# A change to a kernel

A Trainium2 kernel in raw Bass. Each change is traced through the code before it is run; then its result is given, and at the end why.

## The inputs

From the reference program:

~~~python
D_MODEL = 1024
BATCH = 1
SEQ = 2048
DEPTH = 1
DEC_BATCH = 1
DEC_SEQ = 64
PAST_LEN = 4096
CHUNK = 64
D_MIX = D_MODEL
ATTN_HEADS = 8
ATTN_KV_HEADS = 2
HEAD_DIM = 64
ATTN_GROUP = ATTN_HEADS // ATTN_KV_HEADS
ATTN_DIM = ATTN_HEADS * HEAD_DIM
KV_DIM = ATTN_KV_HEADS * HEAD_DIM
WINDOW = 128
GLA_HEADS = 4
GLA_DK = 32
GLA_DV = 64
GLA_KDIM = GLA_HEADS * GLA_DK
GLA_VDIM = GLA_HEADS * GLA_DV
GLA_LOWRANK = 16
GLA_TAU = 16.0
CONV_DIM = D_MIX - ATTN_DIM - GLA_VDIM
CONV_WIDTH = 31
NORM_EPS = 1e-6
NEG_INF = -1e30
IN_SPLITS = (ATTN_DIM, KV_DIM, KV_DIM, ATTN_DIM,
             GLA_KDIM, GLA_KDIM, GLA_VDIM, GLA_VDIM, GLA_LOWRANK,
             CONV_DIM, CONV_DIM, CONV_DIM)
IN_COLS = 2832
kernel_name = 'hybrid_streaming_encoder_step'
_drawn_inputs = setup_inputs
def setup_inputs(seed: int = 0) -> dict:
    key = jax.random.key(seed)
    ks = jax.random.split(key, 24)
    f32 = jnp.float32
    nrm = lambda k, shape, scale: jax.random.normal(k, shape, f32) * scale
    win_rows = min(WINDOW, PAST_LEN)
    return {
        'x_prompt': nrm(ks[0], (BATCH, SEQ, D_MODEL), 1.0),
        'x_sample': nrm(ks[1], (DEC_BATCH, DEC_SEQ, D_MODEL), 1.0),
        'cache_k': nrm(ks[2], (DEPTH, DEC_BATCH, win_rows, ATTN_KV_HEADS, HEAD_DIM), 1.0),
        'cache_v': nrm(ks[3], (DEPTH, DEC_BATCH, win_rows, ATTN_KV_HEADS, HEAD_DIM), 0.5),
        'state_gla': nrm(ks[4], (DEPTH, DEC_BATCH, GLA_HEADS, GLA_DK, GLA_DV), 0.5),
        'state_conv': nrm(ks[5], (DEPTH, DEC_BATCH, CONV_WIDTH - 1, CONV_DIM), 0.5),
        'norm_gain': 1.0 + nrm(ks[6], (DEPTH, D_MODEL), 0.05),
        'w_in': nrm(ks[7], (DEPTH, D_MODEL, IN_COLS), D_MODEL ** -0.5),
        'q_norm_gain': 1.0 + nrm(ks[8], (DEPTH, HEAD_DIM), 0.05),
        'k_norm_gain': 1.0 + nrm(ks[9], (DEPTH, HEAD_DIM), 0.05),
        'attn_sinks': nrm(ks[10], (DEPTH, ATTN_HEADS), 0.5),
        'gla_w_gate_up': nrm(ks[11], (DEPTH, GLA_LOWRANK, GLA_KDIM), GLA_LOWRANK ** -0.5),
        'gla_b_gate': nrm(ks[12], (DEPTH, GLA_KDIM), 0.1),
        'gla_norm_gain': 1.0 + nrm(ks[13], (DEPTH, GLA_DV), 0.05),
        'conv_w': nrm(ks[14], (DEPTH, CONV_WIDTH, CONV_DIM), CONV_WIDTH ** -0.5),
        'conv_b': nrm(ks[15], (DEPTH, CONV_DIM), 0.02),
        'conv_ln_gain': 1.0 + nrm(ks[16], (DEPTH, CONV_DIM), 0.05),
        'conv_ln_bias': nrm(ks[17], (DEPTH, CONV_DIM), 0.02),
        'conv_w_pw': nrm(ks[18], (DEPTH, CONV_DIM, CONV_DIM), CONV_DIM ** -0.5),
        'conv_b_pw': nrm(ks[19], (DEPTH, CONV_DIM), 0.02),
        'w_out': nrm(ks[20], (DEPTH, D_MIX, D_MODEL), D_MIX ** -0.5),
    }
def setup_inputs(seed=0):
    import zlib
    import numpy as np
    out = dict(_drawn_inputs(seed))
    spreads = {}
    factors = {'q_norm_gain': 23.857,
     'attn_sinks': 57.84,
     'gla_norm_gain': 3.987,
     'conv_b': 8.0,
     'conv_ln_gain': 5.26,
     'conv_ln_bias': 28.061,
     'conv_b_pw': 8.0}
    for name, (base, spread) in spreads.items():
        noise = np.random.default_rng([zlib.crc32(name.encode()), seed]).standard_normal(out[name].shape)
        drawn = base * np.exp(spread * noise) if base else spread * noise
        out[name] = __import__('jax').numpy.asarray(drawn.astype(out[name].dtype))
    for name, factor in factors.items():
        out[name] = (out[name] * factor).astype(out[name].dtype)
    return out
~~~

## The kernel

This version passes the check below. Parts that the changes do not touch are left out, as marked.

~~~python
from contextlib import ExitStack
import numpy as np
import concourse.bass as bass
from concourse import mybir
ALU = mybir.AluOpType
ACT = mybir.ActivationFunctionType
AX = mybir.AxisListType
F32 = mybir.dt.float32
F32R = mybir.dt.float32r
BF16 = mybir.dt.bfloat16
U16 = mybir.dt.uint16
U32 = mybir.dt.uint32
P = 128
D = 1024
KT = D // P
SEQ = 2048
DEC = 64
CHUNK = 64
TILES = SEQ // P + 1
LAST = TILES - 1
HEADS, KVH, HD = 8, 2, 64
# ... lines 22 to 25 left out
CD = 256
CJ = CD // P
# ... lines 28 to 30 left out
PAIRS = HEADS // 2
BAND = 3 * CHUNK
# ... lines 33 to 39 left out
NB = SEQ // 256
WIDE = 256 + DEC
END = NB
# ... lines 43 to 47 left out
OPENING = (0, 1)
# ... lines 49 to 64 left out
class Tile:
# ... lines 66 to 73 left out
    def real(self):
        return not self.fixed or 0 <= self.n < TILES
# ... lines 76 to 85 left out
def groups_before(b):
    return 0 if b <= 0 else b + 1
def tiles(b):
    return [i for _, _, _, own in groups(b) for i in own]
# ... lines 90 to 104 left out
SLOT = slots()
# ... lines 106 to 130 left out
W_OUT = KT * sum(WIDTH_B[:3])
W_COLS = W_OUT + 4 * D
def build(nc, ins, consts, x_T, outs):
# ... lines 134 to 139 left out
    def sb(name, shape, dt=F32, ctx=es):
        return ctx.enter_context(nc.sbuf_tensor(name, shape, dt))
    def sem(name):
        return es.enter_context(nc.semaphore(name))
    with es:
# ... lines 145 to 168 left out
        bias = sb("bias", [P, PAIRS, BAND], BF16, ea)
# ... lines 170 to 216 left out
        ybg, ybc = [sb(f"yb{s}", [P, CJ, 2 * WIDE], F32R) for s in ("g", "c")]
# ... lines 218 to 248 left out
        cl = sb("cl", [P, CJ, WIDE])
        cth = sb("cth", [P, CJ, WIDE])
# ... lines 251 to 257 left out
        wpw = part("wpw").rearrange("p (j n) -> p j n", n=CD)
        convw = part("convw").rearrange("p (j n) -> p j n", n=CW)
        convp = part("convp").rearrange("p (j n) -> p j n", n=CJ)
        uh = part("uh").rearrange("p (j n) -> p j n", n=HIST)
        T = [es.enter_context(nc.psum_tensor(f"T{i}", [P, 512], F32)) for i in range(3)]
        J = [es.enter_context(nc.psum_tensor(f"J{i}", [P, 512], F32)) for i in range(3)]
        S = [es.enter_context(nc.psum_tensor(f"S{i}", [P, 512], F32)) for i in range(2)]
# ... lines 265 to 287 left out
        A, B = Pass("a", CHUNKS_A, (0, 1, 2)), Pass("b", CHUNKS_B, (0, 1, 2, 3))
# ... lines 289 to 311 left out
        slot_done = sem("projection_or_output_done")
# ... lines 313 to 333 left out
        cnT_psum, cl_ready, cth_ready, cs_ready = (sem("cnT_psum"), sem("ln_affine_ready"), sem("conv_tanh"),
                                                  sem("conv_silu"))
        pw_psum, yc_ready, yc_hi, yc_lo = sem("pw_psum"), sem("conv_y_ready"), sem("conv_y_hi"), sem("conv_y_lo")
# ... lines 337 to 366 left out
        def split_hi(ps, a, b):
            for n, (part, k, what, col, width) in list(enumerate(ps.pieces))[a:b]:
# ... lines 369 to 377 left out
                scale = gain[:, k:k + 1] if part == "in" else 1.0
                nc.scalar.activation(weights(col, width)[0], stage(stage_of(ps, n))[:, 0:width], ACT.Copy,
                                     scale=scale).then_inc(ps.whi, 1)
        def split_lo(ps, a, b):
            for n, (part, k, what, col, width) in list(enumerate(ps.pieces))[a:b]:
                nc.vector.wait_ge(ps.whi, n + 1)
                src = stage(stage_of(ps, n))[:, 0:width]
                hi, lo = weights(col, width)
# ... lines 386 to 388 left out
                else:
                    nc.vector.tensor_tensor(lo, src, f(hi), ALU.subtract).then_inc(ps.wlo, 1)
# ... lines 391 to 408 left out
        def load_x_tokens(t):
            need(nc.sync, x_squared, t.n)
            src, rows = x_rows(io["x_prompt"], io["x_sample"], t)
            nc.sync.dma_start(xtok[0:rows, :], src).then_inc(x_token, 16)
            if t.n == LAST:
                nc.sync.dma_start(xtok[DEC:P, :], src).then_inc(x_token, 16)
        def load_x(t):
            need(nc.sync, x_stored[t.par], 16 * t.half)
            src, rows = (xT_s[:, :, :], DEC) if t.n == LAST else (xT_p[t.n], P)
            nc.sync.dma_start(xraw[t.par][:, :, 0:rows], src).then_inc(A.x_loaded[t.par], 16)
# ... lines 419 to 426 left out
        def load_pair(b):
# ... lines 428 to 433 left out
            else:
                nc.sync.wait_ge(slot_done, last_of_x(b - 1) + 1)
# ... lines 436 to 443 left out
        def split_pair_hi(b, i):
# ... lines 445 to 448 left out
            if b == 1:
                nc.scalar.wait_ge(slot_done, last_of_x(0) + 1)
            cols = pair_cols(b, i)
            nc.scalar.activation(xbh[:, :, cols], raw_pair(b)[:, :, cols], ACT.Copy).then_inc(xb_hi, 1)
        def split_pair_lo(b, i):
            nc.vector.wait_ge(xb_hi, tile_no(b, i) + 1)
            cols = pair_cols(b, i)
            nc.vector.tensor_tensor(xbl[:, :, cols], raw_pair(b)[:, :, cols], f(xbh[:, :, cols]), ALU.subtract).then_inc(
                xb_lo, 1)
        def split_pair_lo_too(b, i):
            nc.gpsimd.wait_ge(xb_hi, tile_no(b, i) + 1)
            cols = pair_cols(b, i)
            nc.gpsimd.tensor_tensor(xbl[:, :, cols], raw_pair(b)[:, :, cols], f(xbh[:, :, cols]), ALU.subtract).then_inc(
                xb_lo, 1)
        def out_rows(b, i, cols=slice(0, D)):
            if i == 2:
                return slice(0, DEC), ys[0, 0:DEC, cols]
            return slice(0, P), yp[0, (2 * b + i) * P:(2 * b + i + 1) * P, cols]
        def load_res_b(b, i):
            n = tile_no(b, i)
            need(nc.sync, B.out_stored[n % 2], 32 * (n // 2))
            rows, src = out_rows(b, i)
            nc.sync.dma_start(res[n % 2][rows, :], src).then_inc(B.res_loaded[n % 2], 16)
        def load_res_end(i):
            rows, src = out_rows(NB - 1, i)
            nc.sync.dma_start(res_end[i], src).then_inc(res_end_loaded[i], 16)
# ... lines 475 to 486 left out
        def load_res(ps, t):
# ... lines 488 to 490 left out
            if ps is A:
                src, rows = x_rows(io["x_prompt"], io["x_sample"], t)
            else:
                src, rows = x_rows(yp, ys, t)
            nc.sync.dma_start(res[t.par][0:rows, :], src).then_inc(ps.res_loaded[t.par], 16)
# ... lines 496 to 508 left out
        def norm_rinv(t):
            col = slice(t.n, t.n + 1)
            nc.gpsimd.wait_ge(x_squared, t.n + 1)
            nc.gpsimd.tensor_tensor(msum[:, col], ssum[:, col], eps_d[:, :], ALU.add).then_inc(x_mean, 1)
# ... lines 513 to 521 left out
        def take_rinv(t):
            nc.scalar.wait_ge(rb_psum, t.n + 1)
            need(nc.scalar, x_normed, t.n)
            nc.scalar.activation(rb[:, :], T[1][:, 0:P], ACT.Copy).then_inc(rb_taken, 1)
        def norm_x(t):
            nc.gpsimd.wait_ge(rb_taken, t.n + 1)
            nc.gpsimd.wait_ge(x_lo, t.n + 2)
            nc.gpsimd.tensor_tensor(xraw[t.par][:, :, :], xraw[t.par][:, :, :],
                                    rb[:, :].unsqueeze(1).to_broadcast([P, KT, P]), ALU.mult).then_inc(x_normed, 1)
        def split_x_hi(t):
# ... lines 532 to 534 left out
            nc.scalar.activation(xhi[t.par][:, :, 0:n], xraw[t.par][:, :, 0:n], ACT.Copy).then_inc(x_hi, 1)
        def split_first_hi(i):
# ... lines 537 to 541 left out
            nc.scalar.activation(xhi[0][:, ks, :], xraw[0][:, ks, :], ACT.Copy).then_inc(x_hi, 1)
# ... lines 543 to 553 left out
        def evacuate(t, c, dst, bank):
            nc.scalar.wait_ge(A.projected[c], t.n + 1)
            nc.scalar.wait_ge(x_rinv, t.n + 1)
            if t.n == LAST:
# ... lines 558 to 560 left out
                nc.scalar.activation(dst[0:DEC, :], bank[0:DEC, :], ACT.Copy,
                                     scale=rinv[0:DEC, t.n:t.n + 1]).then_inc(A.taken[c], 1)
# ... lines 563 to 578 left out
        def project(ps, t, c, bank, half=None):
# ... lines 580 to 590 left out
            if low_last:
                for k in ks:
                    hi, lo = weights(base + k * width, width)
# ... lines 594 to 597 left out
            for k in ks:
                hi, lo = weights((k * width,) if c == 3 else base + k * width, width)
# ... lines 600 to 611 left out
        def output(ps, t, h, bank):
# ... lines 613 to 616 left out
            for k in range(4):
                col = W_OUT + k * D + h * 512
                hi, lo = weights(col, 512)
# ... lines 620 to 683 left out
        def _(sp):
# ... lines 685 to 748 left out
            for b in range(NB + 1):
# ... lines 750 to 765 left out
                if b == NB - 1:
                    sp.wait_ge(slot_done, SLOT["gq", b, 0] + 1)
# ... lines 768 to 788 left out
        def _(pool):
# ... lines 790 to 792 left out
            def qk_rinv(n):
                pool.wait_ge(n_step, 4 * n.n + 2)
                nc.gpsimd.tensor_tensor(qms[:, :], qss[:, :], eps_h[:, 0:10], ALU.add).then_inc(n_mean, 1)
                pool.wait_ge(n_mean, n.n + 1)
                nc.gpsimd.tensor_tensor(qr[:, :], qms[:, :], mhalf[:, 0:10], ALU.pow).then_inc(n_rinv, 1)
            def body_a(t):
# ... lines 799 to 801 left out
                if t.n == -1:
                    norm_x(B0)
# ... lines 804 to 807 left out
                if t.real():
# ... lines 809 to 816 left out
                    elif (t + 2).real():
                        pool.wait_ge(x_wide, t.n + 3)
                    else:
                        pool.wait_ge(n_rinv, t.n + 1)
                        pool.wait_ge(x_normed, TILES)
# ... lines 822 to 827 stand in the diff
                if n.real() and n.n > 0:
                    qk_rinv(n)
                if t.n == 0:
# ... lines 831 to 837 stand in the diff
            nc.gpsimd.memset(stp[:, :], 0.0).then_inc(zeros_b, 1)
            nc.gpsimd.memset(asb[:, :, :, :], 0.0).then_inc(zeros_b, 1)
            nc.gpsimd.memset(qbd[:, :, :], 0.0).then_inc(zeros_b, 1)
# ... lines 841 to 865 left out
            def gate(b, n):
# ... lines 867 to 871 left out
                nc.gpsimd.tensor_tensor(dst, dst, graw[n % 2][:, 0:w], ALU.add).then_inc(gate_done, 1)
# ... lines 873 to 891 left out
        def _(act):
            act.wait_ge(first_consts, 16)
            def glu_tanh(b, j):
                n = SLOT["cgl", b, j]
                act.wait_ge(slot_done, n + 1)
                need(act, u_ready, 2 * b + j)
                nc.scalar.activation(th[:, 0:width(b)], bank_of("cgl", b, j)[:, 0:width(b)], ACT.Tanh, scale=0.5).then_inc(
                    th_ready, 1)
            def body_a(t):
# ... lines 901 to 923 left out
                if t.real():
                    act.wait_ge(qk_psum, 2 * t.n + 1)
                    cs = slice(0, len(chunks_of(t)))
                    for i in range(2):
                        nc.scalar.activation(qT[half_rows(i), :, cs, i, :],
                                             T[2][half_rows(i), :].rearrange("p (h c q) -> p h c q", c=2, q=CHUNK)[:, :, cs, :],
                                             ACT.Copy).then_inc(qk_hi, 1)
# ... lines 931 to 1009 left out
                if t.real():
# ... lines 1011 to 1017 left out
                    for u in own_units(t, P_ACT):
                        nc.scalar.activation(unit(u), unit(u), ACT.Copy,
                                             scale=rden[:, u:u + 1]).then_inc(p_ready[1], 1)
# ... lines 1021 to 1046 left out
            def y_hi_half(t, g):
# ... lines 1048 to 1050 left out
                nc.scalar.activation(yhi[:, 2 * g:2 * g + 2, 0:n], osum[:, 2 * g:2 * g + 2, 0:n],
                                     ACT.Copy).then_inc(A.y_hi, 1)
            def key_hi(cols, slots):
                for g in range(KVH):
                    for o in range(2):
                        dst = kT[half_rows(o), g, o, slots, :]
                        nc.scalar.activation(dst, T[0][half_rows(g), cols].unsqueeze(1).to_broadcast([HD, dst.shape[1], P]),
                                             ACT.Copy).then_inc(qk_hi, 1)
            def cache_v_hi():
                nc.scalar.activation(vcat[1][:, :, 0:HD], ckv[:, 1, :].rearrange("p (h d) -> p h d", d=HD),
                                     ACT.Copy).then_inc(cv_hi, 1)
# ... lines 1062 to 1070 left out
            def take_v(b, i):
                n = SLOT["gv", b, i]
                act.wait_ge(slot_done, n + 1)
# ... lines 1074 to 1076 left out
                src, dst = (slice(DEC, P), slice(0, DEC)) if i == 2 else (slice(0, P), slice(0, P))
                nc.scalar.activation(glr1[dst, i, 0:LR], bank_of("gv", b, i)[src, 0:LR], ACT.Copy).then_inc(gv_taken, 1)
                nc.scalar.activation(gvt[dst, i, :], bank_of("gv", b, i)[src, LR:LR + 256], ACT.Copy).then_inc(gv_taken, 1)
            def first_tap(b):
                frames = UB - HIST if b == 0 else 256
                act.wait_ge(params_ready, 2 + CJ * b)
# ... lines 1083 to 1085 left out
                for j in range(CJ):
                    nc.scalar.activation(acc[:, j, 0:frames], ub[b % 2][:, j, 0:frames], ACT.Identity,
                                         scale=cwh[:, j, 0:1], bias=convp[:, 0, j:j + 1]).then_inc(params_ready, 1)
            def take_gate(b, n):
# ... lines 1090 to 1092 left out
                act.wait_ge(slot_done, m + 1)
# ... lines 1094 to 1099 left out
                nc.scalar.activation(dst, bank_of("gg" if n < 2 else "cg", b, n % 2)[:, 0:w], ACT.Tanh, scale=0.5).then_inc(gate_raw, 1)
            def take_lowrank(b):
# ... lines 1102 to 1104 left out
                nc.scalar.activation(glrT[0:LR + 1, 0:width(b)], T[0][0:LR + 1, 0:width(b)], ACT.Copy).then_inc(lr_T, 1)
            def log_decay(b):
# ... lines 1107 to 1110 left out
                nc.scalar.activation(ez[:, 0:w], ez[:, 0:w], ACT.Ln, bias=1.0).then_inc(z_ln, 1)
            def decays(b):
# ... lines 1113 to 1115 left out
                for c in range(w // CHUNK):
                    nc.scalar.activation(e2[:, c * CHUNK:(c + 1) * CHUNK], bb[:, c * CHUNK:(c + 1) * CHUNK], ACT.Exp,
                                         scale=-1.0, bias=bb[:, (c + 1) * CHUNK - 1:(c + 1) * CHUNK])
# ... lines 1119 to 1121 left out
            def take_kend(b):
                act.wait_ge(kT_psum, b + 1)
                need(act, su_psum, tile_no(b, 0))
                last = nc.scalar.activation(ke[:, 0:2, :], T[0][:, 0:256].rearrange("p (i n) -> p i n", n=P), ACT.Copy)
                if b == 0:
                    last = nc.scalar.activation(ke[0:DEC, 2, :], T[0][0:DEC, 256:384], ACT.Copy)
                last.then_inc(ke_taken, 1)
            def q_blocks(b):
                act.wait_ge(q_ready, b + 1)
                need(act, a_psum, tile_no(b, 0))
                for h in range(GH):
                    rows = slice(h * GK, (h + 1) * GK)
                    last = nc.scalar.activation(qbd[rows, h, 0:width(b)], qt[rows, 0:width(b)], ACT.Copy)
                last.then_inc(qbd_ready, 1)
            def conv_silu(g):
                gi, off, w, own = g
                if gi == 0:
                    act.wait_ge(consts_b, N_CONSTS_B)
# ... lines 1140 to 1145 stand in the diff
                act.wait_ge(cl_ready, 2 * gi + 2)
                nc.scalar.activation(cth[:, :, off:off + w], cl[:, :, off:off + w], ACT.Tanh, scale=0.5).then_inc(
                    cth_ready, 1)
            def ln_scale(g):
                gi, _, w, own = g
                rows = slice(0, min(w, P))
                bank = T[2] if own == (2,) else S[0]
                act.wait_ge(ln_r, gi + 1)
                act.wait_ge(yg_lo, gi + 1)
                for n, i in enumerate(own):
                    last = nc.scalar.activation(cn[rows, i, :], bank[rows, 256 * n:256 * n + 256], ACT.Identity,
                                                scale=rs[rows, i:i + 1], bias=nmr[rows, i:i + 1])
# ... lines 1158 to 1163 stand in the diff
                    act.wait_ge(B.wlo, OUT_HI + STAGES if dst is ybg else len(B.pieces))
                    act.wait_ge(A.out_psum, 2 * TILES)
                else:
                    act.wait_ge(slot_done, SLOT["out", b - 1, 2 * tiles(b - 1)[-1] + 1] + 1)
                nc.scalar.activation(dst[:, :, off:off + w], src, ACT.Copy, scale=scale).then_inc(done, 1)
# ... lines 1169 to 1192 left out
            def take_rest(h):
                act.wait_ge(A.out_psum, 2 * LAST + h + 1)
                nc.scalar.activation(spare(h), bank_of("outa", LAST, h)[DEC:P, :], ACT.Copy).then_inc(o_low, 1)
            def take_rest_b(h):
                act.wait_ge(slot_done, SLOT["out", 0, 4 + h] + 1)
# ... lines 1198 to 1200 left out
                nc.scalar.activation(gvt[0:DEC, 2, :], bank[DEC:P, 256:512], ACT.Copy).then_inc(o_low, 1)
# ... lines 1202 to 1270 left out
        def _(dve):
# ... lines 1272 to 1277 left out
            def glu(b, j):
                n = SLOT["cv", b, j]
                dve.wait_ge(slot_done, n + 1)
# ... lines 1281 to 1284 left out
                nc.vector.scalar_tensor_tensor(ub[b % 2][:, j, U0:U0 + 256], th[:, 0:256], 1.0, bank_of("cv", b, j)[:, 0:256],
                                               ALU.add, ALU.mult).then_inc(u_ready, 1)
# ... lines 1287 to 1295 left out
            def y_sum(t, g):
                dve.wait_ge(o_low, 2 * t.n + g + 1)
                cs, n = len(chunks_of(t)), tokens(t)
                for e in range(2):
                    pick = lambda b: b[:, 0:256 * cs].rearrange("p (c j e q) -> p e c j q", c=cs, j=2,
                                                                q=CHUNK)[:, e, :, :, :]
                    nc.vector.tensor_tensor(
                        osum[half_rows(e), 2 * g:2 * g + 2, 0:n].rearrange("p j (c q) -> p c j q", q=CHUNK),
                        pick(S[g][0:HD, :]), pick(olo[:, :]), ALU.add).then_inc(o_sum, 1)
            def y_gate(t, g):
                n = tokens(t)
                dve.wait_ge(o_sum, 4 * t.n + 2 * g + 2)
                nc.vector.scalar_tensor_tensor(osum[:, 2 * g:2 * g + 2, 0:n], osum[:, 2 * g:2 * g + 2, 0:n], 0.5,
                                               gth[:, 256 * g:256 * g + 256].rearrange("p (j n) -> p j n", n=P)[:, :, 0:n],
                                               ALU.mult, ALU.mult).then_inc(y_gated, 1)
# ... lines 1311 to 1317 left out
            def qk_square(t):
# ... lines 1319 to 1325 left out
                nc.vector.tensor_reduce(qss[:, :], qkn[:, :].rearrange("p (h d) -> p h d", d=HD), AX.X,
                                        ALU.add).then_inc(n_step, 1)
            def body_a(t):
                t1, t2 = t + 1, t + 2
                def scores_max(n):
                    for c in chunks_of(t):
                        u = 2 * n + c
                        cols = slice((2 - c) * CHUNK if t.n == 0 else 0, BAND)
                        nc.vector.tensor_tensor_reduce(
                            out=unit(u)[:, cols], in0=S[n % 2][:, c * BAND:(c + 1) * BAND][:, cols],
                            in1=bias[:, n, cols], scale=1.0, scalar=sinks[:, n:n + 1],
                            op0=ALU.add, op1=ALU.max, accum_out=mx[:, u:u + 1]).then_inc(s_max, 1)
                def scores_neg(n):
                    nc.vector.tensor_scalar(nmx[:, 2 * n:2 * n + 2], mx[:, 2 * n:2 * n + 2], -1.0, None,
                                            ALU.mult).then_inc(s_neg, 1)
                if t.n == 2:
                    dve.wait_ge(ident_loaded, 16 * 3)
                    nc.vector.tensor_tensor(heads(ckv[:, 0, :]), heads(ckv[:, 0, :]),
# ... lines 1344 to 1350 stand in the diff
                    dve.wait_ge(cv_hi, 1)
                    nc.vector.tensor_tensor(vcat[1][:, :, HD:P], heads(ckv[:, 1, :]),
                                            f(vcat[1][:, :, 0:HD]), ALU.subtract).then_inc(cv_lo, 1)
# ... lines 1354 to 1368 left out
                if t.real():
# ... lines 1370 to 1409 left out
                if t.real():
# ... lines 1411 to 1422 left out
                    nc.vector.tensor_tensor(by_pair(sdif), sinks[:, 0:PAIRS].unsqueeze(2).to_broadcast([P, PAIRS, 2]),
                                            by_pair(nmx), ALU.add).then_inc(s_diff, 1)
# ... lines 1425 to 1439 left out
                if t.real():
                    dve.wait_ge(s_exp, 4 * t.n + 4)
                    dve.wait_ge(s_esink, t.n + 1)
                    nc.vector.tensor_tensor(den[:, :], esum[:, :], esink[:, :], ALU.add).then_inc(s_den, 1)
# ... lines 1444 to 1453 left out
                def pT_lo(g):
                    dve.wait_ge(pt_hi, 4 * t.n + 1 + g * (1 + len(chunks_of(t))))
                    cols = slice(0, 256 * len(chunks_of(t)))
                    nc.vector.tensor_tensor(ptlo[:, g, cols], T[2 * g][:, cols], f(pthi[:, g, cols]),
                                            ALU.subtract).then_inc(pt_lo, 1)
# ... lines 1459 to 1470 left out
                if t1.real():
# ... lines 1472 to 1486 left out
                if t.n == LAST:
                    split_lo(B, 3 * STAGES, 4 * STAGES)
                if t.n > 0 and t.n < TILES:
# ... lines 1490 to 1505 stand in the diff
                    split_lo(B, 4 * STAGES, 5 * STAGES)
            over_tiles(dve, body_a)
            def history(b):
                if b == 0:
                    nc.vector.memset(ub[0][:, :, 0:HIST], 0.0)
                    nc.vector.tensor_scalar(ub[0][:, :, U1 - HIST:U1], uh[:, :, :], 2.0, None, ALU.mult).then_inc(
                        hist_ready, 1)
                else:
                    nc.vector.tensor_copy(ub[b % 2][:, :, 0:HIST], ub[(b - 1) % 2][:, :, 256:U0 + 256]).then_inc(
                        hist_ready, 1)
            def tap_order(b):
                lead = CONV_LEAD if b == NB - 1 else 0
                return [(tap, j) for j in range(CJ) for tap in range(lead)] + [
                    (tap, j) for tap in range(lead, CW) for j in range(CJ)]
            def conv(b, a, e):
                frames = UB - HIST if b == 0 else 256
                base = conv_steps(b)
                by_act = CJ if b == 0 else 0
                order = tap_order(b)
                for n in range(max(a, by_act), e):
                    tap, j = order[n]
                    src = ub[b % 2][:, j, tap:tap + frames]
                    w = cwh[:, j, tap:tap + 1]
                    if tap == 0:
                        dve.wait_ge(u_ready, 2 * b + (j + 1 if b == NB - 1 else 2))
                        if j == 0:
                            dve.wait_ge(hist_ready, b + 1)
                            dve.wait_ge(cT_psum, groups_before(b))
                        nc.vector.tensor_scalar(acc[:, j, 0:frames], src, w, convp[:, 0, j:j + 1], ALU.mult,
                                                ALU.add).then_inc(conv_step, 1)
                        continue
                    if tap == 1 and b == 0:
                        dve.wait_ge(params_ready, 2 + CJ * b + j + 1)
                    else:
                        dve.wait_ge(conv_step, base + order.index((tap - 1, j)) + 1 - by_act)
                    nc.vector.scalar_tensor_tensor(acc[:, j, 0:frames], src, w, acc[:, j, 0:frames], ALU.mult,
                                                   ALU.add).then_inc(conv_step, 1)
# ... lines 1543 to 1547 left out
            def o_sums(g):
# ... lines 1549 to 1551 left out
                nc.vector.tensor_reduce(oss[rows, own[0] * GH:own[-1] * GH + GH],
                                        on[rows, own[0]:own[-1] + 1, :].rearrange("p i (h d) -> p (i h) d", d=GV), AX.X,
                                        ALU.add).then_inc(go_ss, 1)
            def o_means(g):
# ... lines 1556 to 1560 left out
                nc.vector.tensor_scalar(oms[rows, cols], oss[rows, cols], GV * EPS, None, ALU.add).then_inc(go_ms, 1)
            def o_norm(g):
                gi, _, w, own = g
                rows = slice(0, min(w, P))
                n = len(own) * GH
                bank = T[0] if own == (2,) else S[1]
                dve.wait_ge(go_r, gi + 1)
                nc.vector.tensor_tensor(
                    on[rows, own[0]:own[-1] + 1, :].rearrange("p i (h d) -> p (i h) d", d=GV),
                    bank[rows, 0:256 * len(own)].rearrange("p (h d) -> p h d", d=GV),
                    orr[rows, own[0] * GH:own[0] * GH + n].unsqueeze(2).to_broadcast([rows.stop, n, GV]),
                    ALU.mult).then_inc(go_n, 1)
            def y_gla(g):
                gi, off, w, own = g
                b = max(gi - 1, 0)
                dve.wait_ge(oT_psum, gi + 1)
                dve.wait_ge(gate_done, 4 * b + 2)
                nc.vector.scalar_tensor_tensor(on_y(g), T[1 if gi == END else 2][:, :].rearrange("p (j n) -> p j n", n=256)[:, :, 0:w],
                                               glagain[:, 0:1], ggate[:, :, off:off + w], ALU.mult, ALU.mult).then_inc(
# ... lines 1580 to 1586 stand in the diff
            def ln_stats(g):
                gi, _, w, own = g
                rows = slice(0, min(w, P))
                dve.wait_ge(cT_psum, gi + 1)
                for n, i in enumerate(own):
                    last = nc.vector.bn_stats(bst[rows, i, :], (T[2] if own == (2,) else S[0])[rows, 256 * n:256 * n + 256])
# ... lines 1593 to 1600 left out
                nc.vector.tensor_scalar(mve[rows, own[0]:own[-1] + 1], mv[rows, own[0]:own[-1] + 1, 1], EPS, None,
                                        ALU.add).then_inc(bn_step, 1)
            def ln_scale_end(g):
                gi, _, w, own = g
                rows = slice(0, min(w, P))
                bank = T[2] if own == (2,) else S[0]
                dve.wait_ge(ln_r, gi + 1)
                need(dve, yg_lo, gi if gi == END else gi + 1)
                for n, i in enumerate(own):
                    last = nc.vector.tensor_scalar(cn_of(g, i)[rows, :], bank[rows, 256 * n:256 * n + 256], mv[rows, i, 0:1],
                                                   rs[rows, i:i + 1], ALU.subtract, ALU.mult)
# ... lines 1612 to 1630 stand in the diff
                nc.vector.tensor_scalar(zm[:, 0:w], T[1][:, 0:w], 0.0, 0.0625, ALU.min, ALU.mult).then_inc(z_parts, 1)
                dve.wait_ge(z_parts, 2 * b + 1)
                nc.vector.scalar_tensor_tensor(ez[:, 0:w], zm[:, 0:w], 32.0, T[1][:, 0:w], ALU.mult,
                                               ALU.subtract).then_inc(z_parts, 1)
            def decay_sums(b):
                w = width(b)
                dve.wait_ge(z_ln, b + 1)
                nc.vector.scalar_tensor_tensor(zm[:, 0:w], ez[:, 0:w], -0.0625, zm[:, 0:w], ALU.mult,
                                               ALU.add).then_inc(la_ready, 1)
                dve.wait_ge(la_ready, b + 1)
                nc.vector.tensor_tensor_scan(bb[:, 0:w], reset[:, 0:w], zm[:, 0:w], 0.0, ALU.mult, ALU.add).then_inc(
                    cum_ready, 1)
            def k_scaled(b):
                n = SLOT["gk", b, 0]
                dve.wait_ge(slot_done, n + 1)
# ... lines 1646 to 1662 left out
            def q_scaled(b):
                n = SLOT["gq", b, 0]
                w = width(b)
                dve.wait_ge(slot_done, n + 1)
# ... lines 1667 to 1686 left out
            def state(b, i):
                n = tile_no(b, i)
                st = sts if i == 2 else stp
                dve.wait_ge(su_psum, n + 1)
                dve.wait_ge(go_psum, n + 1)
                at = 256 * (i % 2)
                for h in range(GH):
                    rows, cols = slice(h * GK, (h + 1) * GK), slice(h * GV, (h + 1) * GV)
                    last = nc.vector.scalar_tensor_tensor(st[rows, cols], st[rows, cols], dec[rows, i:i + 1],
                                                          T[1][rows, at + h * GV:at + (h + 1) * GV], ALU.mult, ALU.add)
                last.then_inc(g_state, 1)
            def add(b, i, h):
# ... lines 1699 to 1705 left out
                dve.wait_ge(slot_done, n + 1)
                dst = res_of(b, m)[rows, h * 512:(h + 1) * 512]
                nc.vector.tensor_tensor(dst, bank_of("out", b, 2 * i + h)[rows, :], dst, ALU.add).then_inc(B.out_added, 1)
# ... lines 1709 to 1714 left out
            def first_block():
# ... lines 1716 to 1728 left out
                conv(0, 18, 22)
                q_full(0)
                dve.wait_ge(zeros_b, 6)
                conv(0, 22, 24)
                mask_scores(0, 0)
                mask_scores(0, 1)
                conv(0, 24, 27)
                split_pair_lo(1, 0)
                split_pair_lo(1, 1)
                state(0, 0)
                conv(0, 27, 30)
                add_out(A, Tile(0, LAST), 0, bank_of("outa", LAST, 0))
                conv(0, 30, 32)
                state(0, 1)
                mask_scores(0, 2)
                add_out(A, Tile(0, LAST), 1, bank_of("outa", LAST, 1))
            def second_block(g, sample):
                conv(0, 32, 36)
# ... lines 1747 to 1766 stand in the diff
                y_gla(sample)
                y_lo(g, on_y(g), ybg, 4.0, yg_hi, yg_lo)
                conv(0, 57, 2 * CW)
                split_lo(B, OUT_LO + 4, OUT_LO + 6)
                logit_parts(1)
                ln_stats(g)
                ln_stats(sample)
                y_lo(sample, on_y(sample), ybg, 4.0, yg_hi, yg_lo)
                decay_sums(1)
# ... lines 1776 to 1783 stand in the diff
                y_conv(sample)
                q_scaled(1)
                y_lo(sample, cl[:, :, 256:WIDE], ybc, 0.25, yc_hi, yc_lo)
                conv(1, 16, 22)
                q_full(1)
                add(0, 0, 0)
                conv(1, 22, 25)
                add(0, 0, 1)
                mask_scores(1, 0)
                mask_scores(1, 1)
            for b in range(NB + 1):
# ... lines 1795 to 1801 left out
                left = CONV_MORE.get(p, CONV)[-1]
                taps = lambda n: conv(b, at[n], at[n + 1])
                if 1 < b < NB:
                    g = done[0]
# ... lines 1806 to 1814 stand in the diff
                    if b == NB - 1:
                        conv(b, 0, CONV_LEAD)
                        glu(b, 1)
                        conv(b, CONV_LEAD, 2 * CONV_LEAD)
                        u_out(b)
                        y_gla(g)
                    elif b == 2:
                        conv(p, left + 4, 58)
                        glu(b, 1)
                        y_gla(g)
                        conv(p, 58, 2 * CW)
                        ln_stats(g)
                    else:
                        conv(p, left + 4, 2 * CW)
# ... lines 1829 to 1855 left out
                if b == NB - 1:
# ... lines 1857 to 1861 left out
                    add(p, 1, 1)
# ... lines 1863 to 1865 left out
                    state(b, 1)
                    y_conv(g)
                    o_norm(g)
                    y_lo(g, cl[:, :, 0:256], ybc, 0.25, yc_hi, yc_lo)
                    y_gla(g)
                    y_lo(g, on_y(g), ybg, 4.0, yg_hi, yg_lo)
                elif b < NB:
                    split_pair_lo(b + 1, 0)
                    add(p, 1, 0)
                    split_pair_lo(b + 1, 1)
                    to = at[8:12] if b > 1 else (25, 28, 33, 37)
                    conv(b, to[0], to[1])
                    state(b, 0)
# ... lines 1879 to 1885 stand in the diff
                        conv(b, 40, 44)
                        add(p, 2, 1)
                        conv(b, 44, 48)
                else:
                    add(p, 1, 0)
                    add(p, 1, 1)
        @block.tensor
        def _(pe):
            def project_b(kind, b, j):
# ... lines 1895 to 1898 left out
                first = (kind, b, j) == ("cgl", 0, 0)
                if first:
                    pe.wait_ge(xb_hi, len(tiles(0)))
                elif (kind, j) == ("cgl", 0):
                    pe.wait_ge(xb_lo, tile_no(b, 0) + len(tiles(b)))
# ... lines 1904 to 1906 left out
                for k, m in order:
# ... lines 1908 to 1910 left out
                    hi, lo = weights(col, P)
                    wt, x = ((hi, xbh), (lo, xbh), (hi, xbl))[m]
                    if first and (k, m) == (0, 2):
                        pe.wait_ge(xb_lo, len(tiles(0)))
                    last = nc.tensor.matmul(bank[:, 0:w], wt, x[:, k, 0:w], start=(k == 0 and m == 0),
                                            stop=(k == KT - 1 and m == 2))
                last.then_inc(slot_done, 1)
# ... lines 1918 to 2055 left out
            def project_v(b, i):
# ... lines 2057 to 2060 left out
                for k in range(KT):
                    hi, lo = weights(KT * B.widths[0] + k * B.widths[1], B.widths[1])
# ... lines 2063 to 2065 left out
                last.then_inc(slot_done, 1)
            def output_b(b, i, h):
                high, low = i * P, y_low_at(i * P)
                bank = empty_bank("out", b, 2 * i + h)
                if h == 0 and (i == 0 or i == 2):
                    pe.wait_ge(yg_lo, groups_before(b + 1) if b > 0 else 1 + i // 2)
                    pe.wait_ge(yc_lo, groups_before(b + 1) if b > 0 else 1 + i // 2)
                for k in range(4):
                    hi, lo = weights(W_OUT + k * D + h * 512, 512)
                    y = (ybg, ybc)[k // 2]
                    products = ((high, hi), (high, lo), (low, hi))[0:2 if i == 2 else 3]
# ... lines 2077 to 2079 left out
                last.then_inc(slot_done, 1)
            def output_gla_first(p, b):
                pe.wait_ge(yg_lo, groups_before(p + 1) if p > 0 else 1)
                for h in range(2):
                    output_half(empty_bank("out", p, h), 0, h, (0, 1), 0)
                kend_T(b)
                pe.wait_ge(yc_lo, groups_before(p + 1) if p > 0 else 1)
                for h in range(2):
# ... lines 2088 to 2095 stand in the diff
                for s in (1, 2):
                    output_half(empty_bank("out", b, s), s // 2, s % 2, (2, 3))
                pe.wait_ge(yg_lo, groups_before(b + 1))
                for s in (0, 1, 2):
                    output_half(bank_of("out", b, s), s // 2, s % 2, (0, 1)).then_inc(slot_done, 1)
                output_half(empty_bank("out", b, 3), 1, 1, (2, 3, 0, 1)).then_inc(slot_done, 1)
            def output_half(bank, i, h, ks, first=2, parts=(0, 1, 2)):
                for k in ks:
                    hi, lo = weights(W_OUT + k * D + h * 512, 512)
                    y = (ybg, ybc)[k // 2]
                    high, low = i * P, y_low_at(i * P)
                    for m in parts:
                        at, wt = ((high, hi), (high, lo), (low, hi))[m]
                        last = nc.tensor.matmul(bank[:, :], y[:, k % 2, at:at + P], wt,
                                                start=(k == first and m == 0),
                                                stop=(k == (first - 1) % 4 and m == 2),
                                                skip_group_check=True)
                return last
            def o_T(g):
                gi, off, w, own = g
# ... lines 2116 to 2127 left out
            def conv_T(g):
                gi, off, w, own = g
# ... lines 2130 to 2143 left out
            def cn_T(g):
                gi, off, w, own = g
                bank = T[0] if own == (2,) or gi == END else S[1]
                pe.wait_ge(cn_ready, gi + 1)
                if gi == END:
                    pe.wait_ge(ke_taken, NB)
                rows = min(w, P)
                for n, i in enumerate(own):
                    for j in range(CJ):
# ... lines 2153 to 2155 left out
            def pointwise(g):
                gi, off, w, own = g
                pe.wait_ge(cs_ready, gi + 1)
                pe.wait_ge(yg_ready, gi if gi == END else groups_before(max(gi - 1, 0) + 1))
                need(pe, yc_ready, gi)
# ... lines 2161 to 2166 stand in the diff
                                                cth[:, k, off:off + w], start=(k == 0), stop=(k == CJ - 1))
                last.then_inc(pw_psum, 1)
            def lowrank_T(b):
                if b == 0:
                    pe.wait_ge(zeros_b, 6)
                pe.wait_ge(gv_taken, 2 * (tile_no(b, 0) + len(tiles(b))))
                for i in tiles(b):
# ... lines 2174 to 2193 left out
            def scores(b, i):
# ... lines 2195 to 2204 left out
                first = kbs[:, 0, :] if i == 2 else kb[:, i, 0:2, :].rearrange("p c n -> p (c n)")
# ... lines 2206 to 2219 left out
            def gla_o(b, i):
# ... lines 2221 to 2229 left out
                nc.tensor.matmul(bank, qt[:, i * P:i * P + rows], st[:, :], start=True, stop=False,
                                 skip_group_check=True)
                for h in range(GH):
                    last = nc.tensor.matmul(bank[:, h * GV:(h + 1) * GV], asb[0:rows, i % 2, h, 0:rows],
                                            gvt[0:rows, i, h * GV:(h + 1) * GV], start=False, stop=(h == GH - 1),
                                            skip_group_check=True)
# ... lines 2236 to 2336 left out
def shape_constants():
# ... lines 2338 to 2340 left out
    bias = (-2.0 ** (-8.0 * (head + 1) / HEADS) * np.abs(q - key)).astype(np.float32)
    bias = (bias.view(np.uint32) >> 16).astype(np.uint16)
# ... lines 2343 to 2350 left out
def packed_params(inputs, reset, mask):
# ... lines 2352 to 2357 left out
    convp = np.stack([by_channel(inputs[n][0]) for n in ("conv_b", "conv_ln_gain", "conv_ln_bias")], 1)
# ... lines 2359 to 2365 left out
def kernel(**inputs):
# ... lines 2367 to 2374 left out
    bias, ident, reset, mask = shape_constants()
# ... lines 2376 to 2392 left out
~~~

## The check

Each version is built for the chip and then run in the instruction-level simulator with its race detector on. The run must end, and the outputs must be finite and agree with the reference within bounds. A version can fail by a data race, a semaphore race, a deadlock, NaN or inf, wrong values, a read of memory that it has not written, or a refusal by the build. The simulator fills memory that was never written with NaN and refuses most reads of bytes that still belong to an earlier tile.

## Change 1, to the kernel above

~~~diff
--- before.py
+++ after.py
@@ -822,6 +822,8 @@
                     for c, src in enumerate((vcat[t.par], vcat[1 - t.par])):
                         nc.gpsimd.tensor_copy(vdup[c][half_rows(c), :, :], src[half_rows(c), :, :]).then_inc(v_same, 1)
                     pool.wait_ge(v_same, 2 * t.n + 2)
+                if t.n == 1:
+                    norm_x(n)
                 if n.n == LAST:
                     add_high(n, 0, raw[:, 0:512])
                     add_high(n, 1, raw[:, 512:768])
@@ -831,7 +833,7 @@
                     norm_rinv(t + 2)
                 if n.n == LAST:
                     add_high(n, 2, agraw[:, :])
-                if t.n >= -1:
+                if t.n >= -1 and t.n != 0:
                     when(t + 2, norm_x)
             over_tiles(pool, body_a)
             pool.wait_ge(A.y_lo, 2 * TILES)
@@ -1140,6 +1142,14 @@
                 bank = T[0] if own == (2,) or gi == END else S[1]
                 act.wait_ge(cnT_psum, gi + 1)
                 need(act, yc_lo, groups_before(max(gi - 1, 0)))
+                if gi == END:
+                    for j in range(CJ):
+                        nc.scalar.activation(cl[:, j, off:off + w], bank[:, j * 256:j * 256 + w], ACT.Identity,
+                                             scale=convp[:, 1, j:j + 1], bias=convp[:, 2, j:j + 1]).then_inc(cl_ready, 1)
+                        act.wait_ge(cl_ready, 2 * gi + j + 1)
+                        nc.scalar.activation(cth[:, j, off:off + w], cl[:, j, off:off + w], ACT.Tanh, scale=0.5).then_inc(
+                            cth_ready, 1)
+                    return
                 for j in range(CJ):
                     nc.scalar.activation(cl[:, j, off:off + w], bank[:, j * 256:j * 256 + w], ACT.Identity,
                                          scale=convp[:, 1, j:j + 1], bias=convp[:, 2, j:j + 1]).then_inc(cl_ready, 1)
@@ -1158,6 +1168,13 @@
                 last.then_inc(cn_ready, 1)
             def y_hi(g, src, dst, scale, ready, done):
                 gi, off, w, own = g
+                if gi == END and dst is ybc:
+                    act.wait_ge(slot_done, SLOT["out", NB - 2, 2 * tiles(NB - 2)[-1] + 1] + 1)
+                    for j in range(CJ):
+                        act.wait_ge(yc_ready, gi + j + 1)
+                        nc.scalar.activation(ybc[:, j, off:off + w], cl[:, j, off:off + w], ACT.Copy, scale=scale).then_inc(
+                            yc_hi, 1)
+                    return
                 act.wait_ge(ready, gi + 1)
                 b = max(gi - 1, 0)
                 if b == 0:
@@ -1344,7 +1361,6 @@
                                             qkgain[:, 0, :].unsqueeze(1).to_broadcast([P, KVH, HD]),
                                             ALU.mult).then_inc(gains_in, 1)
                 if t.n == LAST:
-                    split_pair_lo(0, 2)
                     split_lo(B, STAGES, 2 * STAGES)
                     y_lo_half(t + -1, 0)
                     y_half(t + -1, 1)
@@ -1490,16 +1506,20 @@
                     add_out(A, t + -1, 0, bank_of("outa", t.n - 1, 0))
                 if t.n in OPENING:
                     y_sum(t, 0)
+                elif t.n == LAST - 1:
+                    pT_lo(1)
+                    y_sum(t, 0)
+                    split_pair_lo(0, 0)
+                    split_pair_lo(0, 2)
+                    y_gate(t, 0)
                 elif t.real():
                     pT_lo(1)
                     y_half(t, 0)
                 if t.n > 0 and t.n < TILES:
                     add_out(A, t + -1, 1, bank_of("outa", t.n - 1, 1))
-                if t.n == LAST - 1:
-                    split_pair_lo(0, 0)
-                elif t.n in OPENING:
+                if t.n in OPENING:
                     y_sum(t, 1)
-                elif t.real():
+                elif t.real() and t.n != LAST - 1:
                     y_lo_half(t, 0)
                     y_half(t, 1)
                 if t.n == LAST:
@@ -1580,7 +1600,7 @@
                                                    yg_ready, 1)
             def y_lo(g, src, dst, scale, hi, done):
                 gi, off, w, own = g
-                dve.wait_ge(hi, gi + 1)
+                dve.wait_ge(hi, gi + (CJ if gi == END and dst is ybc else 1))
                 low = y_low_at(off)
                 nc.vector.scalar_tensor_tensor(dst[:, :, low:low + w], src, scale, f(dst[:, :, off:off + w]),
                                                ALU.mult, ALU.subtract).then_inc(done, 1)
@@ -1612,19 +1632,29 @@
                 last.then_inc(cn_ready, 1)
             def conv_gate(g):
                 gi, off, w, own = g
+                if gi == END:
+                    for j in range(CJ):
+                        dve.wait_ge(cth_ready, gi + j + 1)
+                        nc.vector.scalar_tensor_tensor(cth[:, j, off:off + w], cth[:, j, off:off + w], 1.0,
+                                                       cl[:, j, off:off + w], ALU.add, ALU.mult).then_inc(cs_ready, 1)
+                    return
                 dve.wait_ge(cth_ready, gi + 1)
                 nc.vector.scalar_tensor_tensor(cth[:, :, off:off + w], cth[:, :, off:off + w], 1.0, cl[:, :, off:off + w],
                                                ALU.add, ALU.mult).then_inc(cs_ready, 1)
             def y_conv(g):
                 gi, off, w, own = g
                 b = max(gi - 1, 0)
-                dve.wait_ge(pw_psum, gi + 1)
                 dve.wait_ge(gate_done, 4 * b + 4)
+                if gi != END:
+                    dve.wait_ge(pw_psum, gi + 1)
                 for j in range(CJ):
+                    if gi == END:
+                        dve.wait_ge(pw_psum, gi + j + 1)
                     last = nc.vector.scalar_tensor_tensor(cl[:, j, off:off + w], T[2][:, j * 256:j * 256 + w],
                                                           bpw2[:, j:j + 1], cgate[b % 2][:, j, off:off + w], ALU.add,
                                                           ALU.mult)
-                last.then_inc(yc_ready, 1)
+                    if gi == END or j == CJ - 1:
+                        last.then_inc(yc_ready, 1)
             def logit_parts(b):
                 w = width(b)
                 dve.wait_ge(z_psum, b + 1)
@@ -1747,20 +1777,17 @@
                 o_sums(g)
                 conv(0, 36, 37)
                 o_means(g)
-                conv(0, 37, 41)
-                o_norm(g)
                 history(1)
                 glu(1, 0)
-                conv(0, 41, 45)
                 state(0, 2)
-                conv(0, 45, 48)
+                o_norm(g)
+                conv(0, 37, 40)
                 o_sums(sample)
-                conv(0, 48, 49)
+                conv(0, 40, 41)
                 o_means(sample)
-                conv(0, 49, 50)
                 glu(1, 1)
-                conv(0, 50, 53)
                 o_norm(sample)
+                conv(0, 41, 53)
                 y_gla(g)
                 split_lo(B, OUT_LO, OUT_LO + STAGES)
                 conv(0, 53, 57)
@@ -1776,8 +1803,9 @@
                 conv(1, 0, 12)
                 conv_gate(g)
                 conv_gate(sample)
-                conv(1, 12, 16)
+                conv(1, 12, 14)
                 y_conv(g)
+                conv(1, 14, 16)
                 split_lo(B, OUT_LO + 6, OUT_LO + 8)
                 k_scaled(1)
                 y_lo(g, cl[:, :, 0:256], ybc, 0.25, yc_hi, yc_lo)
@@ -1806,9 +1834,10 @@
                     o_sums(g)
                     conv(p, left, min(left + 1, 2 * CW))
                     o_means(g)
+                    state(p, 1)
+                    history(b)
+                    o_norm(g)
                     conv(p, left + 1, min(left + 4, 2 * CW))
-                    o_norm(g)
-                    history(b)
                     if b == NB - 1:
                         ln_stats(g)
                     glu(b, 0)
@@ -1879,7 +1908,6 @@
                     conv(b, to[1], to[2])
                     add(p, 1, 1)
                     conv(b, to[2], to[3])
-                    state(b, 1)
                     if b == 1:
                         conv(b, 37, 40)
                         add(p, 2, 0)
@@ -2088,8 +2116,9 @@
                     output_half(bank_of("out", p, h), 0, h, (2, 3), 0).then_inc(slot_done, 1)
             def output_end(b):
                 first = empty_bank("out", b, 0)
-                pe.wait_ge(yc_hi, groups_before(b + 1))
-                output_half(first, 0, 0, (2, 3), parts=(0, 1))
+                for j in range(CJ):
+                    pe.wait_ge(yc_hi, groups_before(b + 1) + j)
+                    output_half(first, 0, 0, (2 + j,), parts=(0, 1))
                 o_T(groups(b)[0])
                 pe.wait_ge(yc_lo, groups_before(b + 1))
                 output_half(first, 0, 0, (2, 3), parts=(2,))
@@ -2161,6 +2190,15 @@
                 pe.wait_ge(cn_ready, groups_before(max(gi - 1, 0) + 1))
                 if gi == END:
                     pe.wait_ge(a_masked, TILES)
+                    for k in range(CJ):
+                        pe.wait_ge(cs_ready, gi + k + 1)
+                        for j in range(CJ):
+                            last = nc.tensor.matmul(T[2][:, j * 256:j * 256 + w], wpw[:, k, j * P:(j + 1) * P],
+                                                    cth[:, k, off:off + w], start=(k == 0), stop=(k == CJ - 1),
+                                                    skip_group_check=True)
+                            if k == CJ - 1:
+                                last.then_inc(pw_psum, 1)
+                    return
                 for j in range(CJ):
                     for k in range(CJ):
                         last = nc.tensor.matmul(T[2][:, j * 256:j * 256 + w], wpw[:, k, j * P:(j + 1) * P],
~~~

### Trace

1. Hunks, in order.
 - Pool `body_a`: `norm_x(n)` is added at `t.n == 1`; `when(t + 2, norm_x)` is skipped at `t.n == 0`. Touches `xraw`, `rb`, `x_normed`.
 - ACT `conv_silu`: END runs per j. Touches `cl`, `cth`, `cl_ready`, `cth_ready`, bank T[0].
 - ACT `y_hi`: END with `ybc` runs per j. Touches `yc_ready`, `yc_hi`.
 - DVE `body_a`: `split_pair_lo(0, 2)` moves from LAST to LAST-1, beside `split_pair_lo(0, 0)`, between `y_sum` and `y_gate`.
 - DVE `y_lo`: waits for `gi + CJ` at END with `ybc`.
 - DVE `conv_gate` and `y_conv`: END per j. Touches `cs_ready`, `pw_psum`, `yc_ready`, T[2].
 - DVE `second_block`: conv ranges, `state(0, 2)` and the `o_norm` calls move.
 - DVE block loop: `state(b, 1)` moves into the next block as `state(p, 1)`; `o_norm` and `history` move.
 - PE `output_end`: the `yc_hi` wait is per j.
 - PE `pointwise`: END is k-outer, j-inner on T[2], with `pw_psum` per j.

2. Pool: does every tile still get one `norm_x`, in order? Call t = -1 covers tile 1, t = 0 covered tile 2, t = 1 covers tile 3. Now t = 0 covers none, and t = 1 runs `norm_x(n)` early, then tile 3 at its end. If n is tile t + 1, as the DVE's `t1` suggests, that is tile 2, and the sequence stays 1, 2, 3. Its waits become `rb_taken >= 3` and `x_lo >= 4`, the same values as before. The binding of n and the consumers in lines 799 to 816 are left out, so no cycle can be shown.

3. END numbering: NB = 2048/256 = 8, so END = 8. Block 0 has group 0 and the sample group 1; block 7 has group 8. Before END the one-per-group semaphores stand at 8 and `cl_ready` at 16.

4. `conv_silu` at END: j = 0 raises `cl_ready` to 17 and waits for `2 * gi + j + 1` = 17; j = 1 raises it to 18 and waits for 18. Each Tanh therefore follows its own affine write. `cth_ready` goes to 9, then 10. `conv_gate` waits for `gi + j + 1` = 9, then 10, and raises `cs_ready` to 9, then 10. Every count is from one queue in order, so each wait names the right half.

5. `y_hi` at END: `y_conv` raises `yc_ready` to 9 and 10, and ACT waits for 9 and 10. `yc_hi` becomes 9 and 10. The `y_lo` wait is 8 + 2 = 10. `output_end` waits `groups_before(8) + j` = 9 + j, thus 9 and 10, before `ybc` halves k = 2 and 3. The slot wait names block NB - 2 = 6, which equals b - 1 for b = 7. These agree.

6. Does `y_conv` overwrite `cl[:, j]` while another engine reads it? The ACT Tanh of half j finished before `cth_ready` reached 9 + j, and `conv_gate` waited for that on the same DVE queue. The pointwise product waited on `cs_ready`, which follows the gate's read of `cl`. That access is ordered.

7. PE `pointwise` at END, run by hand with w = 256. T[2] is `[P, 512]` F32, which is 2048 bytes per partition, exactly one bank. j = 0 owns columns 0 to 255 and j = 1 owns columns 256 to 511 of that same bank, on all four quadrants.
 - k = 0, j = 0: `start=(k == 0)` is true. The bits of the whole bank clear, then columns 0 to 255 are written with the k = 0 product and their bits set.
 - k = 0, j = 1: start is true again. The Trainium skill's PSUM page says a first_mm matmul clears the bits across the entire 2 KiB bank for the quadrants it writes, whichever bytes it writes. The bits of columns 0 to 255 are now clear; their data stays. Columns 256 to 511 are written and set.
 - k = 1, j = 0: start is false. The bits of columns 0 to 255 are clear, so the product overwrites instead of adding. The k = 0 partial sum is lost.
 - k = 1, j = 1: the bits are set, so this one adds correctly.

8. Could something between restore the bits for j = 0? The loop body holds only the two matmuls and `pe.wait_ge(cs_ready, gi + k + 1)`. `skip_group_check=True` turns off a check; it is not a flag that changes the bits. The old loop, j-outer, finished both k for j = 0 before the start of j = 1, so its second clear did no harm. The suspicion is confirmed: output channels 0 to 127 of the pointwise product hold only `wpw[:, 1]` times `cth[:, 1]` for the 256 tokens of block 7.

9. Does the lost half reach an output? `y_conv` reads `T[2][:, 0:w]` into `cl[:, 0]` with `bpw2` and `cgate`; `y_hi` and `y_lo` carry it to `ybc`; `output_end` multiplies `ybc[:, 0]` for k = 2 into the last 256 prompt rows. About half of each affected pointwise sum is missing, over 128 mix channels. With `conv_ln_bias` and `conv_ln_gain` scaled up, the convolution branch is not small. All values stay finite.

10. The same bank has a second question: `pw_psum` reaches 9 after k = 1, j = 0, and DVE may then read columns 0 to 255 of T[2] while PE writes columns 256 to 511 for k = 1, j = 1. `pe` waits on nothing between the two products. The bytes are disjoint, but the bank and quadrants are shared, and the PSUM page calls that a collision when both accesses are in flight. Overlap depends on timing, and nothing printed shows whether the detector counts disjoint columns.

11. State move: blocks 1 to 6 lose `state(b, 1)`, and b = 2 to 7 gain `state(p, 1)`, p = 1 to 6. Block 0 keeps its call in `first_block`, and block 7 its own. The `g_state` sequence remains (b, 0), (b, 1), (b + 1, 0). The call waits on `su_psum` and `go_psum` of block p, raised by earlier PE work. The reuse waits of T[1] and `dec` are in left-out lines.

12. `second_block`: the ranges run 36-37, 37-40, 40-41, 41-53, 53-57, so no tap is skipped or repeated. Block 1's are 0-12, 12-14, 14-16, 16-22, also whole. `split_pair_lo(0, 2)` waits for `xb_hi >= 3`; the ACT placement is left out, and `project_b` needs the same three increments either way. The omitted LAST-1 half work is still called at LAST as `y_lo_half(t + -1, 0)` and `y_half(t + -1, 1)`.

13. Weighing: the lost partial sum in step 7 happens on every schedule and raises no error by itself. The shared-bank read in step 10 is possible and would be met slightly later in the same stage, but might stop the run before the comparison. No counter disagrees and no new operand is illegal. The forecast is finite but wrong values in the last prompt rows, with a bank conflict as the runner-up.

Verdict before the run: it gives wrong values (chance of passing: 4 in 100).

### Result

The version failed with a data race.

~~~text
PsumBankConflict: PSUM bank conflict (core 0): DVE READ(T2) and the earlier PE WRITE(T2) both use PSUM bank 2, partitions 0-31, and nothing orders them: the earlier instruction is PE instruction #5424 and engine DVE is only synchronized with PE instructions through #5423.
Prior Instruction I-13369 :  PE Matmult out=[dt.float32@T2_set+256:[[512, 128], [1, 256]]] in=[dt.float32@cth_set+320:[[640, 128], [1, 256]], dt.float32@params_set+592:[[1235, 128], [1, 128]]] start_tensor_calc=False stop_tensor_calc=True tile_size=(128, 128) tile_position=(0, 0)  update:S[pw_psum]++1
Current Instruction I-6611 : DVE TensorScalarPtr wait:S[pw_psum]>=9 out=[dt.float32@cl_set:[[640, 128], [1, 256]]] in=[dt.float32@T2_set:[[512, 128], [1, 256]], dt.float32@bpw2_set:[[2, 128], [1, 1]], dt.float32@cgate1_set:[[640, 128], [1, 256]]] op0=AluOpType.add reverse0=False op1=AluOpType.mult reverse1=False apply_transpose=False is_tensor_scalar_addr=False is_scalar_tensor_tensor=True is_tensor_tensor_scan=False negate_second_output=False  update:S[conv_y_ready]++1
~~~

## Trying a fix

Step 10 found it: DVE's `pw_psum` >= 9 covers PE through #5423, while #5424 writes columns 256 to 511 of `T2`. The read needs `gi + CJ` = 10. Step 7's second clear is mended too: only the bank's first product may start.

~~~diff
--- before.py
+++ after.py
@@ -1650,5 +1650,5 @@
                 for j in range(CJ):
                     if gi == END:
-                        dve.wait_ge(pw_psum, gi + j + 1)
+                        dve.wait_ge(pw_psum, gi + CJ)
                     last = nc.vector.scalar_tensor_tensor(cl[:, j, off:off + w], T[2][:, j * 256:j * 256 + w],
                                                           bpw2[:, j:j + 1], cgate[b % 2][:, j, off:off + w], ALU.add,
@@ -2195,5 +2195,5 @@
                         for j in range(CJ):
                             last = nc.tensor.matmul(T[2][:, j * 256:j * 256 + w], wpw[:, k, j * P:(j + 1) * P],
-                                                    cth[:, k, off:off + w], start=(k == 0), stop=(k == CJ - 1),
+                                                    cth[:, k, off:off + w], start=(k == 0 and j == 0), stop=(k == CJ - 1),
                                                     skip_group_check=True)
                             if k == CJ - 1:
~~~

`pw_psum` reaches 10 on the last product, so both DVE reads of T[2] follow every PE write. The single start clears the whole bank; (k, j) = (0, 1) then overwrites clear bits and both k = 1 products add. Split gate, `yc_ready` and `yc_hi` counts stay. The risk is a fault in the moved `state` or output tail that this stop hid, but the run had already come as far as END. Chance of passing: 85 in 100.

The patched version passed the check.

The pass confirms the two lines together; no run tested either alone, so wrong values from step 7's second start stay unmeasured, and the patched version was not run on a chip. The patch cures the fault. It gives up one overlap, the first half's DVE read beside the last product, which one bank does not allow. The halves of tanh, gate, `yc_ready` and `yc_hi` stay split. The moved `state` calls passed only with the rest.

## Why change 1 failed

The deciding rule is in the message and on the PSUM page of the Trainium skill: order accesses by bank and quadrant, not by address. Before the change, one increment after both halves, and a DVE wait for it, kept every read of the bank behind its last write.

The results on a chip would be wrong. The page reports a collision error and wrong data when such accesses overlap, and the lost k = 0 partial sum on trn2 needs no overlap at all.

The trace in hindsight. Step 10 found the exact pair, then left it open: "Overlap depends on timing, and nothing printed shows whether the detector counts disjoint columns." The check's text names only "a data race" and does not settle this, but the PSUM page says to guard by bank and quadrant and reports collisions at disjoint columns of one bank. A race detector looks for a missing order, and with no wait before k = 1, j = 1 the order is missing on every schedule.

Step 13 therefore ranked wrongly by calling this "possible" and the lost sum certain. The missing order and the lost sum are both certain by the printed code; only whether the two accesses collide on a chip depends on timing. The conflict is reported at the DVE read in `y_conv`, whereas wrong values are only found when the finished outputs are compared. Step 7's account of the cleared bits follows the PSUM page. The counts in steps 3 to 5 hold on recount.

To carry over. When one increment for a whole PSUM bank is split into one per half, check whether the producer still writes the other half of that bank, in the same 32-partition quadrants, after the first increment. Treat such an unordered pair as a race that is met before any wrong value is compared.
